# A change to a kernel

A Trainium2 kernel in raw Bass. Each change is traced through the code before it is run; then its result is given, and at the end why.

## The inputs

From the reference program:

~~~python
D_MODEL = 1024
BATCH = 1
SEQ = 512
DEPTH = 1
HEAD_DIM = 64
N_HEADS_MOBA = 8
N_HEADS_DSA = 8
ROT_DIM = HEAD_DIM // 4
ROPE_THETA = 500000.0
MOBA_BLOCK = 256
MOBA_TOPK = 3
MOBA_Q_CHUNK = 16
IDX_HEADS = 8
IDX_DIM = 64
DSA_TOPK_MAX = 256
DSA_Q_CHUNK = 64
N_GROUPS = 4
EXPERTS_PER_GROUP = 8
N_EXPERTS = N_GROUPS * EXPERTS_PER_GROUP
EXPERT_TOPK = 2
D_EXPERT = 512
MOE_ROWS = 256
PLE_DIM = 256
RMS_EPS = 1e-6
A_W = N_HEADS_MOBA * HEAD_DIM
B_W = N_HEADS_DSA * HEAD_DIM
IQ_W = IDX_HEADS * IDX_DIM
IN_SPLITS = (A_W, A_W, A_W, B_W, B_W, B_W, IQ_W, IDX_DIM, IDX_HEADS, D_MODEL, D_MODEL)
IN_COLS = sum(IN_SPLITS)
kernel_name = "hybrid_moba_dsa_hiermoe_ple"
_drawn_inputs = setup_inputs
def setup_inputs(seed: int = 0) -> dict:
    key = jax.random.key(seed)
    ks = jax.random.split(key, 20)
    f32 = jnp.float32
    nrm = lambda k, shape, fan_in: jax.random.normal(k, shape, f32) * (fan_in ** -0.5)
    gain = lambda k: 1.0 + 0.05 * jax.random.normal(k, (DEPTH, D_MODEL), f32)
    return {
        "x": jax.random.normal(ks[0], (BATCH, SEQ, D_MODEL), f32),
        "p": jax.random.normal(ks[1], (DEPTH, BATCH, SEQ, PLE_DIM), f32),
        "g_attn": gain(ks[2]),
        "w_in": nrm(ks[3], (DEPTH, D_MODEL, IN_COLS), D_MODEL),
        "w_br_a": nrm(ks[4], (DEPTH, A_W, D_MODEL), A_W),
        "w_br_b": nrm(ks[5], (DEPTH, B_W, D_MODEL), B_W),
        "w_out": nrm(ks[6], (DEPTH, D_MODEL, D_MODEL), D_MODEL),
        "g_ffn": gain(ks[7]),
        "w_grp": nrm(ks[8], (DEPTH, D_MODEL, N_GROUPS), D_MODEL),
        "b_grp": 0.01 * jax.random.normal(ks[9], (DEPTH, N_GROUPS), f32),
        "w_rt": nrm(ks[10], (DEPTH, D_MODEL, N_EXPERTS), D_MODEL),
        "b_rt": 0.01 * jax.random.normal(ks[11], (DEPTH, N_EXPERTS), f32),
        "w_gate": nrm(ks[12], (DEPTH, N_EXPERTS, D_MODEL, D_EXPERT), D_MODEL),
        "w_up": nrm(ks[13], (DEPTH, N_EXPERTS, D_MODEL, D_EXPERT), D_MODEL),
        "w_down": nrm(ks[14], (DEPTH, N_EXPERTS, D_EXPERT, D_MODEL), D_EXPERT),
        "g_ple": gain(ks[15]),
        "w_ple_gate": nrm(ks[16], (DEPTH, D_MODEL, D_MODEL), D_MODEL),
        "w_ple_proj": nrm(ks[17], (DEPTH, PLE_DIM, D_MODEL), PLE_DIM),
        "g_final": 1.0 + 0.05 * jax.random.normal(ks[18], (D_MODEL,), f32),
    }
def setup_inputs(seed=0):
    import zlib
    import numpy as np
    out = dict(_drawn_inputs(seed))
    spreads = {}
    factors = {'b_grp': 11.523, 'b_rt': 4.321, 'g_ple': 6.316}
    for name, (base, spread) in spreads.items():
        noise = np.random.default_rng([zlib.crc32(name.encode()), seed]).standard_normal(out[name].shape)
        drawn = base * np.exp(spread * noise) if base else spread * noise
        out[name] = __import__('jax').numpy.asarray(drawn.astype(out[name].dtype))
    for name, factor in factors.items():
        out[name] = (out[name] * factor).astype(out[name].dtype)
    return out
~~~

## The kernel

This version passes the check below. Parts that the changes do not touch are left out, as marked.

~~~python
import numpy as np
import concourse.bass as bass
from concourse import mybir
ALU = mybir.AluOpType
ACT = mybir.ActivationFunctionType
AX = mybir.AxisListType
F32 = mybir.dt.float32
I32 = mybir.dt.int32
F32R = mybir.dt.float32r
P = 128
S = 512
D = 1024
NT = S // P
KD = D // P
HD = 64
NH = 8
AW = NH * HD
ROT = HD // 4
HALF = ROT // 2
THETA = 500000.0
DSA_TOPK = min(256, S // 4)
NG, EPG = 4, 8
NE = NG * EPG
FE = 512
PLE = 256
EPS = 1e-6
NEG = -1.0e30
MARK = -3.0e38
CH = NT
HALF_W = 2048
RAW, RAW_E = 4, 6
SPLIT, SPLIT_E = 3, 4
AHEAD = 2
FIRST = 64
NOVER = 4 * S // (P + 1)
OOB = 1 << 20
IN_OFF = dict(qa=0, ka=AW, va=2 * AW, qb=3 * AW, kb=4 * AW, vb=5 * AW, iq=6 * AW,
              ix=7 * AW, ga=7 * AW + HD + NH, gb=7 * AW + HD + NH + D)
CONST_COLS = {}
_at = 0
for _name, _n in (("ident", P), ("before", P), ("causal", 2 * P * (NT + 1) // 2), ("cos", NT * NH * HALF),
                  ("sin", NT * NH * HALF), ("ones", P), ("desc_group", NT * NG), ("desc_expert", NT * NE),
                  ("four_e", NT * NE), ("token", NT), ("code", 1), ("limit", 1), ("places", 16)):
    CONST_COLS[_name] = (_at, _at + _n)
    _at += _n
NCONST = _at
def constants():
    c = np.zeros((P, NCONST), np.float32)
    def put(name, value):
        a, b = CONST_COLS[name]
        c[:, a:b] = np.asarray(value, np.float32).reshape(P, b - a)
    row = np.arange(P)
    put("ident", np.eye(P))
    put("before", row[:, None] < row[None, :])
    causal = np.zeros((P, P * (NT + 1)), np.float32)
    causal[:, P * NT:] = np.where(row[None, :] <= row[:, None], 0.0, NEG)
    put("causal", causal)
    inv = (1.0 / (np.float32(THETA) ** (np.arange(0, ROT, 2, dtype=np.float32) / np.float32(ROT)))).astype(np.float32)
    ang = np.arange(S, dtype=np.float32)[:, None] * inv[None, :]
    for name, f in (("cos", np.cos), ("sin", np.sin)):
        t = f(ang).reshape(NT, P, 1, HALF).transpose(1, 0, 2, 3)
        put(name, np.broadcast_to(t, (P, NT, NH, HALF)))
    put("ones", np.ones((P, P)))
    put("desc_group", np.broadcast_to(NG - np.arange(NG), (P, NT, NG)))
    put("desc_expert", np.broadcast_to(NE - np.arange(NE), (P, NT, NE)))
    put("four_e", np.broadcast_to(CH * np.arange(NE), (P, NT, NE)))
    put("token", np.arange(NT)[None, :] * P + row[:, None])
    put("code", row)
    put("limit", np.where(row % CH == 0, FIRST, P * (row % CH)))
    put("places", np.broadcast_to(np.arange(16), (P, 16)))
    return c
def attention_steps(branch):
    units = [(h, t) for h in range(NH) for t in range(NT)]
    out = []
    for u in range(len(units) + 3):
        if 2 <= u < len(units):
            out.append(("scores", branch, u))
        if 2 <= u < len(units) + 2:
            out.append(("turn_p", branch, u - 2))
        if u >= 3:
            out.append(("pv", branch, u - 3))
    return out
def front_steps():
    z = lambda name: [("z", name, i) for i in range(1 if name == "ix" else 2)]
    turn = lambda name, n: [("turn", name, c) for c in range(n)]
    rel = lambda t: [("rel", t, h) for h in range(NH)]
    st = turn("h", KD)
    st += z("iq") + [("rope", "iq", 0)] + z("ix")
    st += z("qa")[:1] + [("ix_back", 0, 0), ("rope", "ix", 0)] + turn("iq", NT) + turn("ix", 1) + rel(1)
    st += z("qa")[1:] + [("rope", "qa", 0)] + rel(2)
    st += z("ka")[:1] + rel(3) + z("ka")[1:] + [("rope", "ka", 0)] + turn("qa", NT)
    rounds = [("topk", r, 0) for r in range(DSA_TOPK // 8)]
    for n, w in enumerate(z("va") + z("qb") + z("kb")):
        if w == ("z", "kb", 1):
            st += [("scores", "a", 0), ("scores", "a", 1)]
        st += [w] + rounds[3 * n:3 * n + 3]
        if n == 0:
            st += turn("ka", NT)
        if w == ("z", "qb", 1):
            st += [("rope", "qb", 0)]
    st += [("select", 0, 0), ("rope", "kb", 0)]
    st += attention_steps("a")
    st += turn("qb", NT) + turn("kb", NT) + z("vb")[:1] + [("scores", "b", 0), ("scores", "b", 1)] + z("vb")[1:]
    st += attention_steps("b")
    st += turn("oa", NT) + turn("ob", NT)
    for n in range(2):
        for x in "ab":
            st += [("gate_" + x, n, 0), ("gate_" + x, n, 1)]
            if (n, x) == (1, "b"):
                st += turn("merged", KD)[:NT]
            st += [("branch_" + x, n, 0)]
    st += turn("merged", KD)[NT:] + [("out", 0, 0), ("out", 0, 1)] + turn("p", PLE // P)
    st += [("out", 1, 0), ("out", 1, 1), ("norm", "ffn", 0)] + turn("h2", KD) + [("router", 0, 0)]
    return st
def back_steps():
    st = [("ple_proj", n, 0) for n in range(2)]
    st += [("norm", "ple", 0)] + [("turn", "h3", c) for c in range(KD)]
    st += [("ple_gate", n, i) for n in range(2) for i in range(2)]
    st += [("norm", "final", 0)]
    return st
FRONT, BACK = front_steps(), back_steps()
WEIGHTS = ("z", "gate_a", "gate_b", "branch_a", "branch_b", "out", "ple_gate", "ple_proj")
N_EXP = 6 * NE
HALVES = [s for s in FRONT if s[0] in WEIGHTS]
N_FRONT = len(HALVES)
TAIL = [s for s in BACK if s[0] in WEIGHTS]
HALF_OF = {s: n for n, s in enumerate(HALVES)}
HALF_OF.update({s: N_FRONT + N_EXP + n for n, s in enumerate(TAIL)})
N_ALL = N_FRONT + N_EXP + len(TAIL)
LAST_OF = {"z": 1, "gate_a": 1, "gate_b": 1, "branch_a": 0, "branch_b": 0, "out": 1, "ple_gate": 1, "ple_proj": 0}
def last_half(s):
    return s[2] == (0 if s[1] == "ix" else LAST_OF[s[0]])
def place_banks():
    where, uses = {}, [0] * 8
    turns = rels = outs = 0
    for s in FRONT + BACK:
        kind = s[0]
        if kind in ("rope", "topk", "select", "norm"):
            continue
        if kind in WEIGHTS:
# ... lines 141 to 154 left out
        elif kind == "rel":
            b = 6 + rels % 2
            rels += 1
        elif kind == "scores":
            b = s[2] % 3
        elif kind == "turn_p":
            b = 4 + s[2] % 2
        elif kind == "pv":
            b = 6 + s[2] % 2
        elif kind == "ix_back":
# ... lines 165 to 170 left out
BANK = place_banks()
GATES = [(s[0], s[1], t) for s in FRONT + BACK if s[0] in ("gate_a", "gate_b", "ple_gate") and s[2] for t in range(NT)]
BRANCHES = [(s[0], s[1], t) for s in FRONT + BACK if s[0] in ("branch_a", "branch_b", "ple_proj") for t in range(NT)]
ROPES = ["iq", "ix", "qa", "ka", "qb", "kb"]
STAGE = {name: n % 2 for n, name in enumerate(ROPES)}
SPLIT_TURNS = ("h", "oa", "ob", "merged", "h2", "h3", "p")
ROW_TURNS = ("h", "merged", "h2", "h3")
def tile_and_half(a, i):
    return (i % NT, i // NT) if a == "merged" else (i // 2, i % 2)
def raw_turn(n):
    if n < N_FRONT:
        return n % RAW, 0, n // RAW + 1
    m = n - N_FRONT
    if m < N_EXP:
        k = m % RAW_E
        return ((N_FRONT + k) % RAW if k < RAW else k), 1, m // RAW_E + 1
    return raw_turn(N_FRONT + (m - N_EXP) % RAW)[0], 2, (m - N_EXP) // RAW + 1
def raw_before(n):
    if n < N_FRONT + RAW:
        return n - RAW
    m = n - N_FRONT
    if m < N_EXP:
        return n - RAW_E
    return N_FRONT + N_EXP - RAW_E + m - N_EXP if m < N_EXP + RAW else n - RAW
def split_slot(n):
    if n < N_FRONT:
        return n % SPLIT
    m = n - N_FRONT
    if m < N_EXP:
        return (N_FRONT + m % SPLIT_E) % SPLIT if m % SPLIT_E < SPLIT else SPLIT
    return split_slot(N_FRONT + (m - N_EXP) % SPLIT)
def split_before(n):
    if n < N_FRONT + SPLIT:
        return n - SPLIT
    m = n - N_FRONT
    if m < N_EXP:
        return n - SPLIT_E
    return N_FRONT + N_EXP - SPLIT_E + m - N_EXP if m < N_EXP + SPLIT else n - SPLIT
assert N_EXP % RAW_E == 0 and N_EXP % SPLIT_E == 0 and 12 % RAW_E == 0 and 12 % SPLIT_E == 0
def layer_kernel(nc, x, p, g_attn, w_in, w_br_a, w_br_b, w_out, g_ffn, w_grp, b_grp, w_rt, b_rt,
                 w_gate, w_up, w_down, g_ple, w_ple_gate, w_ple_proj, g_final, const, out):
    K = 1024
# ... lines 213 to 221 left out
    def sb(name, region, shape, dt=F32, skip=0):
        return nc.alloc_sbuf_tensor_at(name, shape, dt, offset=start[region] + skip)
    misc_at = [0]
    def tiny(name, shape, dt=F32):
        n = 4 * int(np.prod(shape[1:]))
        at = misc_at[0]
        misc_at[0] += (n + 31) // 32 * 32
        assert misc_at[0] <= size["misc"], name
        return nc.alloc_sbuf_tensor_at(name, shape, dt, offset=start["misc"] + at)
    def sem(name):
        return nc.alloc_semaphore(name)
# ... lines 233 to 244 left out
    stage_z = sb("z_chunks", "stage", [P, 2, NT, AW])[:]
    act_hi = sb("act_hi", "hi", [P, KD, S], F32R)
    act_lo = sb("act_lo", "lo", [P, KD, S], F32R)
    qt = sb("qt", "qk", [P, NT, S])[:]
    kt_ = sb("kt", "qk", [P, NT, S], skip=8 * K)[:]
    v_sb = sb("v", "v", [P, NT, AW])[:]
    rope_t = sb("rope_t", "rope", [P, NT, NH, 2 * ROT])
    work = sb("work", "work", [P, 9 * P])
    o_sb = {"a": sb("o_a", "o", [P, NT, AW])[:], "b": sb("o_b", "o", [P, NT, AW], skip=8 * K)[:]}
    iqt = sb("iqt", "o", [P, NT, S], skip=8 * K)[:]
    ikt = sb("ikt", "ik", [P, S])
    small = sb("small", "small", [P, 6, S])
    ot_hi = {x_: sb(f"ot_{x_}_hi", "qk", [P, NT, S], F32R, skip=8 * K * n)[:] for n, x_ in enumerate("ab")}
    ot_lo = {x_: sb(f"ot_{x_}_lo", "v", [P, NT, S], F32R, skip=8 * K * n)[:] for n, x_ in enumerate("ab")}
    xres = sb("x_after", "o", [P, NT, D])[:]
    squares = sb("squares", "o", [P, NT, D])[:]
    rt = sb("rt", "work", [P, 8 * NT * NE])
    xg = sb("xg", "stage", [P, 2, D])[:]
    y_sb = sb("y", "stage", [P, 2, D], skip=8 * K)[:]
    xt_hi = sb("xt_hi", "hi", [P, KD * P], F32R, skip=8 * K)[:]
    xt_lo = sb("xt_lo", "hi", [P, KD * P], F32R, skip=12 * K)[:]
    assert 2 * FIRST == P
    ht_hi = sb("ht_hi", "lo", [P, FE // P, P], F32R, skip=8 * K)[:]
    ht_lo = sb("ht_lo", "lo", [P, FE // P, P], F32R, skip=10 * K)[:]
    y_in = sb("y_in", "qk", [P, 2, 2 * D])[:]
    proj_sb = sb("ple_projected", "v", [P, 2, NT, 512])[:]
    assert size["v"] + size["rope"] + size["work"] >= 16 * K
    pin = sb("p_rows", "v", [P, NT, PLE])[:]
    pt_hi = sb("pt_hi", "v", [P, 2, S], F32R, skip=4 * K)[:]
    pt_lo = sb("pt_lo", "v", [P, 2, S], F32R, skip=8 * K)[:]
    iws = tiny("iws", [P, NT, NH])
    m8 = tiny("m8", [P, NT, 8])
    stat = tiny("stat", [P, 24])
    eps = tiny("eps", [P, 1])
    nm = tiny("nm", [P, 4])
    rs = tiny("rs", [P, 4])
    ri = tiny("ri", [P, 4])
    br = tiny("br", [P, NG + NE])
    table = tiny("table", [P, NE * CH + 2 * CH, 4], I32)
    row_of = tiny("row_of", [P, 2, 4], I32)
    pair_of = tiny("pair_of", [P, 2, 4], I32)
    rs_small = tiny("rs_small", [P, 32 * NT])
    rows = tiny("rows", [P, 2 * NT, 4], I32)
    dest = tiny("dest", [P, 2 * NT], I32)
    over_f = tiny("over_f", [P, 32])
    over = tiny("over", [P, 32], I32)
    wr = sb("wr", "ik", [P, KD, NG + NE])
    wr_hi = tiny("wr_hi", [P, KD, NG + NE], F32R)
    wr_lo = tiny("wr_lo", [P, KD, NG + NE], F32R)
    logits = small[:, 4, 0:NT * (NG + NE)].rearrange("p (t k) -> p t k", t=NT)
    member = rt[:, 4 * NT * NE:5 * NT * NE].rearrange("p (t e) -> p t e", t=NT)
    member_wide = small[:, 3, :].rearrange("p (t k) -> p t k", t=NT)
    score_at = {1: 0, 2: 2 * P, 3: 5 * P}
    def score(t):
        return work[:, score_at[t]:score_at[t] + (t + 1) * P]
    def turn_dst(s):
        _, a, i = s
        if a == "ix":
            return ikt[:]
        if a in ("iq", "qa", "qb", "ka", "kb"):
            return {"iq": iqt, "qa": qt, "qb": qt, "ka": kt_, "kb": kt_}[a][:, i, :]
        if a in ROW_TURNS:
            t, h = tile_and_half(a, i)
            return [v[:, 4 * h:4 * h + 4, t * P:(t + 1) * P] for v in (act_hi, act_lo)]
        hi, lo = {"oa": (ot_hi["a"], ot_lo["a"]), "ob": (ot_hi["b"], ot_lo["b"]), "p": (pt_hi, pt_lo)}[a]
        return hi[:, i, :], lo[:, i, :]
    def c(name):
        a, b = CONST_COLS[name]
        return cst[:, a:b]
    def c4(name, k):
        return c(name).rearrange("p (t k) -> p t k", k=k)
    ident = c("ident")
    psum = nc.alloc_psum_tensor("psum", [P, 8, S], F32)
    bank = [psum[:, b, :] for b in range(8)]
    h2_d = nc.dram_tensor("h2_rows", [S, D], F32, kind="Internal").ap()
    pairs_d = nc.dram_tensor("pair_rows", [2 * S, D], F32, kind="Internal").ap()
    table_d = nc.dram_tensor("slot_table", [P * NE * CH, 4], I32, kind="Internal").ap()
# ... lines 322 to 335 left out
    roped, pool_chain, dve_chain = sem("roped"), sem("pool_chain"), sem("dve_chain")
    acc_done = sem("acc_done")
    max_done, mark_done, selected = sem("max_done"), sem("mark_done"), sem("selected")
    exp_done = sem("exp_done")
    x_back, h2_out = sem("x_back"), sem("h2_out")
    ngmax_done, gexp_done, e2_done = sem("ngmax_done"), sem("gexp_done"), sem("e2_done")
# ... lines 342 to 354 left out
    def claim(pe, step):
        b, n = BANK[step]
        if n > 1:
            pe.wait_ge(bank_drained[b], n - 1)
        return bank[b]
    def filled(eng, step):
        b, n = BANK[step]
        eng.wait_ge(bank_filled[b], n)
        return bank[b]
    def drained(eng, step):
        b, n = BANK[step]
        eng.wait_ge(bank_drained[b], n)
    def tile_of(s, t):
        return (s[0], s[1], "tile", t)
    def half_view(buf, n, k):
        w = HD + NH if n == HALF_OF[("z", "ix", 0)] else HALF_W // 4
        return buf[:, 0:k * w].rearrange("p (k n) -> p k n", k=k)
    def tiles_in(s):
        return KD if s[1] == "ix" else PLE // P if s[0] == "ple_proj" else 4
    def columns_of(n):
        if n == HALF_OF[("z", "ix", 0)]:
            return KD * (HD + NH)
        return HALF_W // 2 if n in (HALF_OF[("ple_proj", 0, 0)], HALF_OF[("ple_proj", 1, 0)]) else HALF_W
    def x_turns(n_rows):
        return psum[:, 0:2, :].rearrange("p b (k s) -> p (b k) s", k=4)[:, :, 0:n_rows]
    def h_turns(n_rows):
        return bank[4].rearrange("p (k s) -> p k s", k=FE // P)[:, :, 0:n_rows]
    def split_high(act, n, i=0):
        b, group, turns = raw_turn(n)
        act.wait_ge(raw_loaded[group][b], 16 * turns + 16 * (12 // RAW_E) * i)
        if split_before(n) == N_FRONT - 1:
            filled(act, ("out", 1, "tile", NT - 1))
        elif split_before(n) >= (0 if n < N_FRONT + SPLIT else N_FRONT):
            act.wait_ge(half_started, split_before(n) + 2 + 12 * i)
        elif n >= N_FRONT:
            for t in range(NT):
                filled(act, ("branch_b", 1, "tile", t))
        w = columns_of(n)
        act.copy(w_hi_at[split_slot(n)][:, 0:w], raw_at[b][:, 0:w]).then_inc(hi_done, 1)
    def split_low(dve, n, i=0):
        dve.wait_ge(hi_done, n + 1 + 12 * i)
        w, k = columns_of(n), split_slot(n)
        dve.tensor_tensor(w_lo_at[k][:, 0:w], raw_at[raw_turn(n)[0]][:, 0:w], w_hi_at[k][:, 0:w].bitcast(F32),
                          ALU.subtract).then_inc(lo_done, 1)
    def xt_view(v, b, n_rows):
        return v[:, b * KD * n_rows:(b + 1) * KD * n_rows].rearrange("p (k s) -> p k s", k=KD)
    EXPERT_HALVES = ("up0", "up1", "gate0", "gate1", "down0", "down1")
    LAST_HALVES = ("up0", "up1", "down0", "down1")
    OVER_HALVES = ("gate0", "gate1", "up0", "up1", "down0", "down1")
    BASE_E = N_FRONT + 2
    def wait_for(eng, sem_, value):
        if not isinstance(value, int) or value > 0:
            eng.wait_ge(sem_, value)
    def unit(u):
        return u // NT, u % NT
    BR = {"a": 0, "b": 1}
    NU = NH * NT
    block = nc.Block()
    block.__enter__()
    @block.sync
    def _(sp):
        w_in_v = w_in[0].rearrange("(k p) n -> p k n", p=P)
        x_v = x[0].rearrange("(t p) d -> p t d", p=P)
        by_rows = lambda w: w.rearrange("(k p) n -> p k n", p=P)
        def load(n, src, i=0):
            before = raw_before(n)
            if before >= (0 if n < N_FRONT + RAW else N_FRONT):
                sp.wait_ge(lo_done, before + 1 + 12 * i)
                if not isinstance(i, int):
                    sp.sem_inc(sp_steps, 1)
            elif n >= N_FRONT:
                sp.wait_ge(logits_t, 1)
            w = columns_of(n)
            k = src.shape[1]
            b, group, _ = raw_turn(n)
            sp.dma_start(raw_at[b][:, 0:w].rearrange("p (k n) -> p k n", k=k), src).then_inc(raw_loaded[group][b], 16)
        def source(s):
            kind, a, i = s
            if kind == "z":
                if a == "ix":
                    return w_in_v[:, :, IN_OFF[a]:IN_OFF[a] + HD + NH]
                return w_in_v[:, 4 * i:4 * i + 4, IN_OFF[a]:IN_OFF[a] + 512]
            if kind in ("gate_a", "gate_b"):
                off = IN_OFF["g" + kind[-1]] + 512 * a
                return w_in_v[:, 4 * i:4 * i + 4, off:off + 512]
            w = {"branch_a": w_br_a, "branch_b": w_br_b, "out": w_out, "ple_gate": w_ple_gate, "ple_proj": w_ple_proj}[kind]
            k = tiles_in(s)
            return by_rows(w[0])[:, k * i:k * (i + 1), a * 512:(a + 1) * 512]
        sp.dma_start(stage_tok[:, 0], x_v[:, 0]).then_inc(x_in[0], 16)
        sp.dma_start(gain[:], g_attn[0:1, :].partition_broadcast(P)).then_inc(gain_in, 16)
# ... lines 445 to 454 left out
        def expert_source(name, e):
            what, h = name[:-1], int(name[-1])
            v = views[what][e]
            return v[:, :, h * 512:(h + 1) * 512] if what == "down" else v[:, 4 * h:4 * h + 4, :]
        def load_expert(e0, i=0):
            e = e0 + 2 * i
            names = EXPERT_HALVES if e0 != NE - 1 else LAST_HALVES
            for r, name in enumerate(names):
                load(BASE_E + 6 * e0 + r, expert_source(name, e + 1 if name.startswith("gate") else e), i)
# ... lines 464 to 507 left out
    def _(pe):
        def transposes(step, views):
            ps = claim(pe, step)
            for n, v in enumerate(views):
                mm = pe.transpose(ps[0:v.shape[1], n * P:(n + 1) * P], v, ident)
            mm.then_inc(bank_filled[BANK[step][0]], 1)
        def product(ps, pairs):
            for n, (a, b) in enumerate(pairs):
                mm = pe.matmul(ps, a, b, start=(n == 0), stop=(n == len(pairs) - 1))
            return mm
        def three(ps, left, right, first, last):
            ops = [(left[0], right[0]), (left[1], right[0]), (left[0], right[1])]
            mms = [pe.matmul(ps, a, b, start=first and n == 0, stop=last and n == 2) for n, (a, b) in enumerate(ops)]
            return mms[0], mms[2]
# ... lines 522 to 538 left out
        def front_step(s):
# ... lines 540 to 542 left out
            if kind == "turn":
# ... lines 544 to 549 left out
                elif a == "oa" and i == 0:
                    drained(pe, ("pv", "a", NU - 1))
                elif a == "ob" and i == 0:
                    drained(pe, ("pv", "b", NU - 1))
                    drained(pe, ("pv", "b", NU - 2))
                elif a == "merged":
                    pe.wait_ge(merged_done, i + 1)
# ... lines 557 to 561 left out
                elif a in ("oa", "ob"):
                    views = [o_sb[a[1]][:, t, i * P:(i + 1) * P] for t in range(NT)]
                elif a == "p":
                    views = [pin[:, t, i * P:(i + 1) * P] for t in range(NT)]
# ... lines 566 to 568 left out
            elif kind == "z":
# ... lines 570 to 572 left out
                if a != "ix":
                    half_product(s, (act_hi, act_lo), 4 * i)
                    return
                n, w = HALF_OF[s], HD + NH
                pe.wait_ge(lo_done, n + 1)
                parts = [half_view(v[split_slot(n)], n, KD) for v in (w_hi_at, w_lo_at)]
# ... lines 579 to 584 left out
            elif kind == "ix_back":
                pe.wait_ge(ix_t, 2)
                ps, w = claim(pe, s), HD + NH
                for t in range(NT):
                    mm = pe.transpose(ps[:, t * w:(t + 1) * w], small[0:w, 5, t * P:(t + 1) * P], ident[0:w, 0:w])
                mm.then_inc(bank_filled[BANK[s][0]], 1)
            elif kind == "rel":
# ... lines 592 to 596 left out
                ps = claim(pe, s)
                lo = HD * (h % 2)
                pe.matmul(ps[:, 0:(t + 1) * P], iqt[lo:lo + HD, h // 2, t * P:(t + 1) * P],
                          ikt[lo:lo + HD, 0:(t + 1) * P], start=True, stop=True
                          ).then_inc(bank_filled[BANK[s][0]], 1)
            elif kind == "scores":
                h, t = unit(i)
                if i == 0:
                    for cc in range(NT):
                        drained(pe, ("turn", "q" + a, cc))
                        drained(pe, ("turn", "k" + a, cc))
                ps = claim(pe, s)
                lo = HD * (h % 2)
                pe.matmul(ps[:, 0:(t + 1) * P], qt[lo:lo + HD, h // 2, t * P:(t + 1) * P],
                          kt_[lo:lo + HD, h // 2, 0:(t + 1) * P], start=True, stop=True
                          ).then_inc(bank_filled[BANK[s][0]], 1)
            elif kind == "turn_p":
                h, t = unit(i)
                pe.wait_ge(exp_done, NU * BR[a] + i + 1)
                transposes(s, [small[:, 2 + i % 2, j * P:(j + 1) * P] for j in range(t + 1)])
            elif kind == "pv":
                h, t = unit(i)
                if i == 0:
                    for tt in range(NT):
                        drained(pe, ("z", "v" + a, "tile", tt))
                drained(pe, ("turn_p", a, i))
                ps = claim(pe, s)
                mm = product(ps[:, 0:HD], [(small[:, 4 + i % 2, j * P:(j + 1) * P], v_sb[:, j, h * HD:(h + 1) * HD])
                                           for j in range(t + 1)])
                mm.then_inc(bank_filled[BANK[s][0]], 1)
# ... lines 627 to 679 left out
        def turn_rows(b, done, n_rows=FIRST):
            pe.sem_inc(pe_steps, 1)
            for k in range(KD):
                mm = pe.transpose(x_turns(n_rows)[:, k, :], xg[0:n_rows, b, k:D:KD], ident[0:n_rows, 0:n_rows])
            mm.then_inc(done, 1)
        def turn_hidden(done, n_rows=FIRST):
            pe.sem_inc(pe_steps, 1)
            for k in range(FE // P):
                mm = pe.transpose(h_turns(n_rows)[:, k, :], small[0:n_rows, 1, k * P:(k + 1) * P],
                                  ident[0:n_rows, 0:n_rows])
            mm.then_inc(done, 1)
# ... lines 691 to 706 left out
        def half_at(name, n, b, i=0):
            pe.wait_ge(lo_done, n + 1 + 12 * i)
            return expert_half(name, b, split_slot(n), half_started)
# ... lines 710 to 767 left out
    def _(act):
        def projected():
            for m in range(2):
                for t in range(NT):
                    tile = ("ple_proj", m, "tile", t)
                    filled(act, ("ple_proj", 1, "tile", NT - 1))
                    act.copy(proj_sb[:, m, t, :], filled(act, tile)).then_inc(bank_drained[BANK[tile][0]], 1)
        def square(n, t, junk):
# ... lines 776 to 786 left out
            if n and t == 0:
                before = {1: "merged", 2: "h2", 3: "h3"}[n]
                for k in range(KD):
                    filled(act, ("turn", before, k))
            act.activation(junk[:, t], (stage_tok if n == 0 else xres)[:, t], ACT.Square, accum_out=stat[:, t:t + 1]
                           ).then_inc(sumsq, 1)
        def square_root(n, t):
            act.wait_ge(sumsq, NT * n + t + 1)
            act.activation(stat[:, 4 + t:5 + t], stat[:, t:t + 1], ACT.Sqrt, scale=1.0 / D, bias=eps[:, 0:1]
                           ).then_inc(root, 1)
        def step(s):
# ... lines 798 to 820 left out
            elif kind == "z":
                if not last_half(s):
                    return
                if a == "ix":
                    act.wait_ge(ix_t, 1)
                    act.copy(small[0:HD + NH, 5, :], bank[7][0:HD + NH, :]).then_inc(ix_t, 1)
                    return
                if a in ROPES and ROPES.index(a) >= 2:
# ... lines 829 to 838 left out
            elif kind == "ix_back":
                v = filled(act, s)[:, 0:NT * (HD + NH)].rearrange("p (t k) -> p t k", t=NT)
                act.copy(stage_z[:, 1, :, 0:HD], v[:, :, 0:HD])
                act.copy(stage_z[:, 1, :, HD:2 * HD], v[:, :, 0:HD])
                act.activation(iws[:], v[:, :, HD:HD + NH], ACT.Copy, scale=float(np.float32(NH ** -0.5))
                               ).then_inc(bank_drained[BANK[s][0]], 1)
            elif kind == "router":
                act.wait_ge(logits_t, 1)
                act.copy(small[0:NG + NE, 5, :], bank[1][0:NG + NE, :]).then_inc(logits_t, 1)
            elif kind in ("gate_a", "gate_b", "ple_gate"):
                if not last_half(s):
                    return
                for t in range(NT):
                    ps, b = filled(act, tile_of(s, t)), BANK[tile_of(s, t)][0]
                    if (kind, a) == ("ple_gate", 1):
                        act.wait_ge(ple_added, t + 1)
                    elif GATES.index((kind, a, t)) >= NT:
                        kk, aa, tt = BRANCHES[GATES.index((kind, a, t)) - NT]
                        drained(act, (kk, aa, "tile", tt))
                    act.activation(small[:, t, :], ps[:], ACT.Sigmoid).then_inc(bank_drained[b], 1)
                    if (kind, a) == ("ple_gate", 1) and t:
                        square(3, t - 1, stage_tok)
            elif kind == "rel":
                n = (a - 1) * NH + i
                ps = filled(act, s)
                b = BANK[s][0]
                if n >= 2:
                    act.wait_ge(acc_done, n - 1)
                act.activation(small[:, n % 2, 0:(a + 1) * P], ps[:, 0:(a + 1) * P], ACT.Relu, scale=HD ** -0.5
                               ).then_inc(bank_drained[b], 1)
            elif kind == "scores":
                h, t = unit(i)
                n = NU * BR[a] + i
                drained(act, s)
                if i >= 2:
                    filled(act, ("turn_p", a, i - 2))
                act.activation(small[:, 2 + i % 2, 0:(t + 1) * P], small[:, i % 2, 0:(t + 1) * P], ACT.Exp,
                               bias=nm[:, i % 4:i % 4 + 1], scale=-1.0, accum_out=rs[:, i % 4:i % 4 + 1]
                               ).then_inc(exp_done, 1)
            elif kind == "turn_p":
                if i % 2:
                    return
                h, t = unit(i)
                b = BANK[s][0]
                ps = filled(act, s)
                if i >= 2:
                    filled(act, ("pv", a, i - 2))
                act.copy(small[:, 4 + i % 2, 0:(t + 1) * P], ps[:, 0:(t + 1) * P]).then_inc(bank_drained[b], 1)
        act.wait_ge(eps_set, 1)
        for t in range(NT):
            square(0, t, squares)
            square_root(0, t)
        act.dma_start(br[:, 0:NG], b_grp[0:1, :].partition_broadcast(P)).then_inc(small_in, 16)
        act.dma_start(br[:, NG:NG + NE], b_rt[0:1, :].partition_broadcast(P)).then_inc(small_in, 16)
        for s in FRONT:
            if s == ("turn", "oa", 0):
                act.wait_ge(normed, NT)
                act.dma_start(gain[:], g_ffn[0:1, :].partition_broadcast(P)).then_inc(gain_in, 16)
            if s == ("scores", "a", 0):
                filled(act, ("rel", NT - 1, NH - 1))
                act.dma_start(wr[:, :, 0:NG], w_grp[0].rearrange("(k p) n -> p k n", p=P)).then_inc(small_in, 16)
                act.dma_start(wr[:, :, NG:NG + NE], w_rt[0].rearrange("(k p) n -> p k n", p=P)).then_inc(small_in, 16)
            if s == ("turn", "oa", 0):
                act.wait_ge(small_in, 64)
                act.copy(wr_hi[:], wr[:]).then_inc(wr_split, 1)
            if s == ("out", 0, 0):
                for t in range(NT):
                    filled(act, ("branch_b", 1, "tile", t))
                act.dma_start(pin, p[0, 0].rearrange("(t p) d -> p t d", p=P)).then_inc(p_in, 16)
            if s == ("router", 0, 0):
                split_high(act, N_FRONT + 2)
                split_high(act, N_FRONT + 3)
            if s == ("gate_a", 0, 0):
# ... lines 912 to 925 left out
        for t in range(NT):
            ins = act.activation(rs_small[:, 4 * NT + NG * t:4 * NT + NG * (t + 1)], logits[:, t, 0:NG], ACT.Exp,
                                 bias=rs_small[:, t:t + 1], accum_out=rs_small[:, NT + t:NT + t + 1])
        ins.then_inc(gexp_done, 1)
        act.wait_ge(e2_done, 1)
# ... lines 931 to 934 left out
        def rows_high(b, done, n_rows=FIRST):
            act.copy(xt_view(xt_hi, b, n_rows), x_turns(n_rows)).then_inc(done, 1)
        def silu(done, n_rows=FIRST):
            act.activation(small[0:n_rows, 0, :], bank[2][0:n_rows, :], ACT.Silu).then_inc(done, 1)
        def hidden_high(done, n_rows=FIRST):
            act.copy(ht_hi[:, :, 0:n_rows], h_turns(n_rows)).then_inc(done, 1)
        def weigh(b, done, n_rows=FIRST):
            act.activation(y_sb[0:n_rows, b], psum[0:n_rows, 5:7, :].rearrange("p b s -> p (b s)"), ACT.Copy,
                           scale=pair_of[0:n_rows, b, 2:3].bitcast(F32)).then_inc(done, 1)
        act.wait_ge(x_turned, 1)
        rows_high(0, xt_hi_done)
# ... lines 946 to 1010 left out
    def _(dve):
        chain = [0]
        def link(ins):
            chain[0] += 1
            ins.then_inc(dve_chain, 1)
            dve.wait_ge(dve_chain, chain[0])
        def norm(n, src, t):
            dve.wait_ge(root, NT * n + t + 1)
            ms, sq, v, y, a, inv = (stat[:, 4 * k + t:4 * k + t + 1] for k in range(6))
            dve.tensor_scalar(v, ms, 1.0 / D, EPS, ALU.mult, ALU.add)
            link(dve.reciprocal(y, sq))
            link(dve.tensor_tensor(a, y, y, ALU.mult))
            link(dve.tensor_tensor(a, a, v, ALU.mult))
            link(dve.tensor_scalar(a, a, -0.5, 1.5, ALU.mult, ALU.add))
            link(dve.tensor_tensor(inv, a, y, ALU.mult))
            if t == 0:
                dve.wait_ge(gain_in, 16 * (n + 1))
            dve.scalar_tensor_tensor(out=stage_tok[:, t], in0=src[:, t], scalar=inv, in1=gain[:],
                                     op0=ALU.mult, op1=ALU.mult).then_inc(normed, 1)
        def step(s):
            kind, a, i = s
# ... lines 1032 to 1049 left out
            if kind == "select":
                select()
                return
            b = BANK[s][0] if s in BANK else None
            if kind == "turn":
                if a not in SPLIT_TURNS:
# ... lines 1056 to 1063 left out
            elif kind == "rel":
                t, h = a, i
                n = (t - 1) * NH + h
                w = (t + 1) * P
                drained(dve, s)
                if n == 0:
                    dve.wait_ge(const_in, 16)
                if h == 0:
                    base = c("causal")[:, (NT - t) * P:(NT + 1) * P]
                else:
                    base = score(t)
                    dve.wait_ge(acc_done, n)
                dve.scalar_tensor_tensor(out=score(t), in0=small[:, n % 2, 0:w], scalar=iws[:, t, h:h + 1],
                                         in1=base, op0=ALU.mult, op1=ALU.add).then_inc(acc_done, 1)
            elif kind == "scores":
                h, t = unit(i)
                w = (t + 1) * P
                n = NU * BR[a] + i
                ps = filled(dve, s)
                if i >= 2:
                    dve.wait_ge(exp_done, n - 1)
                bias = score(t) if a == "b" and t else c("causal")[:, (NT - t) * P:(NT + 1) * P]
                dve.tensor_tensor_reduce(out=small[:, i % 2, 0:w], in0=ps[:, 0:w], in1=bias, scale=-HD ** -0.5,
                                         scalar=3.0e38, op0=ALU.add, op1=ALU.min, accum_out=nm[:, i % 4:i % 4 + 1]
                                         ).then_inc(bank_drained[b], 1)
            elif kind == "turn_p":
                if not i % 2:
                    return
                h, t = unit(i)
                ps = filled(dve, s)
                if i >= 2:
                    filled(dve, ("pv", a, i - 2))
                dve.tensor_copy(small[:, 4 + i % 2, 0:(t + 1) * P], ps[:, 0:(t + 1) * P]).then_inc(bank_drained[b], 1)
            elif kind == "pv":
                h, t = unit(i)
                link(dve.reciprocal(ri[:, i % 4:i % 4 + 1], rs[:, i % 4:i % 4 + 1]))
                ps = filled(dve, s)
                dve.tensor_scalar(o_sb[a][:, t, h * HD:(h + 1) * HD], ps[:, 0:HD], ri[:, i % 4:i % 4 + 1], None, ALU.mult
                                  ).then_inc(bank_drained[b], 1)
            elif kind in ("branch_a", "branch_b"):
                gate = "gate_" + kind[-1]
                for t in range(NT):
                    tile = tile_of(s, t)
                    drained(dve, (gate, a, "tile", t))
                    ps, b = filled(dve, tile), BANK[tile][0]
                    dst = stage_tok[:, t, a * 512:(a + 1) * 512]
                    if kind == "branch_a":
                        dve.tensor_tensor(dst, small[:, t, :], ps[:], ALU.mult).then_inc(bank_drained[b], 1)
                    else:
                        tmp = small[:, 4 + t % 2, :]
                        dve.tensor_tensor(tmp, small[:, t, :], ps[:], ALU.mult).then_inc(bank_drained[b], 1)
                        drained(dve, tile)
                        drained(dve, ("branch_a", a, "tile", t))
                        dve.tensor_tensor(dst, dst, tmp, ALU.add).then_inc(merged_done, 1)
            elif kind == "out":
                if not last_half(s):
                    return
                for t in range(NT):
                    tile = tile_of(s, t)
                    ps, b = filled(dve, tile), BANK[tile][0]
                    dve.wait_ge(x_back, 16)
                    dst = xres[:, t, a * 512:(a + 1) * 512]
                    dve.tensor_tensor(dst, dst, ps[:], ALU.add).then_inc(bank_drained[b], 1)
                    if a and t:
                        norm(1, xres, t - 1)
            elif kind == "ple_gate":
                if not last_half(s):
                    return
                for t in range(NT):
                    drained(dve, ("ple_proj", a, "tile", t))
                    drained(dve, ("ple_gate", a, "tile", t))
                    link(dve.tensor_tensor(small[:, t, :], small[:, t, :], proj_sb[:, a, t, :], ALU.mult))
                    dst = xres[:, t, a * 512:(a + 1) * 512]
                    dve.tensor_tensor(dst, dst, small[:, t, :], ALU.add).then_inc(ple_added, 1)
        n_turned = [0]
        def topk_round(r):
            if r == 0:
                dve.wait_ge(acc_done, (NT - 1) * NH)
            for t in range(1, NT):
                if r:
                    dve.wait_ge(mark_done, (NT - 1) * (r - 1) + t)
                dve.max(m8[:, t, :], score(t)).then_inc(max_done, 1)
            for t in range(1, NT):
                dve.wait_ge(max_done, (NT - 1) * r + t)
                dve.match_replace(score(t), m8[:, t, :], score(t), MARK).then_inc(mark_done, 1)
        def select():
            for t in range(1, NT):
                dve.wait_ge(mark_done, (NT - 1) * (DSA_TOPK // 8 - 1) + t)
                dve.tensor_scalar(score(t), score(t), 0.9 * MARK, NEG, ALU.is_gt, ALU.mult).then_inc(selected, 1)
            dve.wait_ge(selected, NT - 1)
        def route():
            def small_col(n):
                return rs_small[:, n * NT:(n + 1) * NT]
            def spread(v, k):
                return v.unsqueeze(2).to_broadcast([P, NT, k])
            def first_largest(dst, src, top, desc, k, tmp):
                link(dve.tensor_reduce(top, src, AX.X, ALU.max))
                link(dve.tensor_tensor(tmp, src, spread(top, k), ALU.is_equal))
                link(dve.tensor_tensor(tmp, tmp, desc, ALU.mult))
                link(dve.tensor_reduce(small_col(9), tmp, AX.X, ALU.max))
                link(dve.tensor_tensor(dst, tmp, spread(small_col(9), k), ALU.is_equal))
            def block_(n, k=NE):
                return rt[:, n * NT * NE:n * NT * NE + NT * k].rearrange("p (t k) -> p t k", t=NT)
# ... lines 1167 to 1174 left out
            first_largest(group, logits[:, :, 0:NG], gmax, c4("desc_group", NG), NG, block_(7, NG))
            dve.tensor_scalar(small_col(0), gmax, -1.0, None, ALU.mult).then_inc(ngmax_done, 1)
            link(dve.tensor_scalar(pen, group, -1.0, -NEG, ALU.add, ALU.mult))
            for g in range(NG):
                ins = dve.tensor_tensor(masked[:, :, g * EPG:(g + 1) * EPG],
# ... lines 1180 to 1182 left out
            first_largest(m1, masked, v1, c4("desc_expert", NE), NE, tmp)
            link(dve.scalar_tensor_tensor(out=masked, in0=m1, scalar=NEG, in1=masked, op0=ALU.mult, op1=ALU.add))
            first_largest(m2, masked, v2, c4("desc_expert", NE), NE, tmp)
            dve.tensor_tensor(small_col(2), v2, v1, ALU.subtract).then_inc(e2_done, 1)
# ... lines 1187 to 1192 left out
            dve.wait_ge(gexp_done, 2)
            link(dve.tensor_scalar(small_col(12), small_col(3), 1.0, None, ALU.add))
            link(dve.reciprocal(small_col(13), small_col(12)))
            link(dve.reciprocal(small_col(14), small_col(1)))
            wv = [rows[:, k * NT:(k + 1) * NT, 2].bitcast(F32) for k in range(2)]
            link(dve.tensor_tensor(wv[0], small_col(13), small_col(14), ALU.mult))
            link(dve.tensor_tensor(wv[1], wv[0], small_col(3), ALU.mult))
            for k in range(2):
                dve.tensor_copy(rows[:, k * NT:(k + 1) * NT, 0], c("token"))
                link(dve.tensor_scalar(rows[:, k * NT:(k + 1) * NT, 1], c("token"), 2.0, float(k), ALU.mult, ALU.add))
            dve.wait_ge(rank_done, 1)
            nec = NE * CH
            both = lambda v: v.unsqueeze(1).to_broadcast([P, 2] + list(v.shape[1:]))
            chosen = rt[:, NT * NE:3 * NT * NE].rearrange("p (k t e) -> p k t e", k=2, t=NT)
            tmp2 = rt[:, 5 * NT * NE:7 * NT * NE].rearrange("p (k t e) -> p k t e", k=2, t=NT)
            rank, chunk, at = (rs_small[:, n * NT:(n + 2) * NT] for n in (16, 18, 20))
            link(dve.tensor_tensor(tmp2, chosen, both(bank[1][:, 0:NT * NE].rearrange("p (t e) -> p t e", t=NT)), ALU.mult))
            link(dve.tensor_reduce(rank.rearrange("p (k t) -> p k t", k=2), tmp2, AX.X, ALU.add))
            link(dve.tensor_tensor(tmp2, chosen, both(c4("four_e", NE)), ALU.mult))
            link(dve.tensor_reduce(at.rearrange("p (k t) -> p k t", k=2), tmp2, AX.X, ALU.add))
            link(dve.tensor_scalar(chunk, rank, float(P), None, ALU.is_ge))
            for cc in range(2, CH):
                link(dve.scalar_tensor_tensor(out=chunk, in0=rank, scalar=float(cc * P), in1=chunk,
                                              op0=ALU.is_ge, op1=ALU.add))
            link(dve.scalar_tensor_tensor(out=at, in0=rank, scalar=float(nec), in1=at, op0=ALU.mult, op1=ALU.add))
            link(dve.scalar_tensor_tensor(out=at, in0=chunk, scalar=float(1 - P * nec), in1=at, op0=ALU.mult, op1=ALU.add))
            link(dve.tensor_copy(dest[:], at))
            dve.sem_inc(rows_ready, 1)
# ... lines 1221 to 1223 left out
            link(dve.tensor_copy(over_f[:, 1:2], bank[3][:, 0:1]))
            dve.tensor_scalar(over_f[:, 8:24], c("places"), over_f[:, 1:2], over_f[:, 0:1], ALU.is_equal, ALU.mult
                              ).then_inc(member_f, 1)
            dve.wait_ge(list_done, 2)
# ... lines 1228 to 1244 left out
        def rows_low(b, done, n_rows=FIRST):
            dve.tensor_tensor(xt_view(xt_lo, b, n_rows), x_turns(n_rows), xt_view(xt_hi, b, n_rows).bitcast(F32),
                              ALU.subtract).then_inc(done, 1)
        def hidden(done, n_rows=FIRST):
            dve.tensor_tensor(small[0:n_rows, 1, :], small[0:n_rows, 0, :], bank[3][0:n_rows, :], ALU.mult
                              ).then_inc(done, 1)
        def hidden_low(done, n_rows=FIRST):
            dve.tensor_tensor(ht_lo[:, :, 0:n_rows], h_turns(n_rows), ht_hi[:, :, 0:n_rows].bitcast(F32), ALU.subtract
                              ).then_inc(done, 1)
# ... lines 1254 to 1304 left out
    def _(pool):
        chain = [0]
        def link(ins):
            chain[0] += 1
            ins.then_inc(pool_chain, 1)
            pool.wait_ge(pool_chain, chain[0])
        def rope(name):
            heads = 2 if name == "ix" else NH
            z = stage_z[:, STAGE[name]].rearrange("p t (h d) -> p t h d", d=HD)[:, :, 0:heads]
            x1, x2 = z[:, :, :, 0:HALF], z[:, :, :, HALF:ROT]
            cos, sin = (c(n).rearrange("p (t h d) -> p t h d", t=NT, h=NH)[:, :, 0:heads] for n in ("cos", "sin"))
            part = [rope_t[:, :, 0:heads, k * HALF:(k + 1) * HALF] for k in range(4)]
            for step in [("ix_back", 0, 0)] if name == "ix" else [("z", name, "tile", t) for t in range(NT)]:
                drained(pool, step)
            for k, (xx, f) in enumerate(((x1, cos), (x2, sin), (x2, cos), (x1, sin))):
                link(pool.tensor_tensor(part[k], xx, f, ALU.mult))
            link(pool.tensor_tensor(x1, part[0], part[1], ALU.subtract))
            link(pool.tensor_tensor(x2, part[2], part[3], ALU.add))
# ... lines 1323 to 1333 left out
        for n in range(2 * NT):
            pool.indirect_dma_start(out=table_d, out_offset=bass.IndirectOffsetOnAxis(ap=dest[:, n:n + 1], axis=0),
                                    in_=rows[:, n, :], in_offset=None, bounds_check=P * NE * CH - 1,
                                    oob_is_err=False).then_inc(table_written, 16)
        def gather(b, done, n_rows=FIRST):
            pool.sem_inc(pool_steps, 1)
            pool.indirect_dma_start(out=xg[0:n_rows, b], out_offset=None, in_=h2_d,
                                    in_offset=bass.IndirectOffsetOnAxis(ap=row_of[0:n_rows, b, 0:1], axis=0),
                                    bounds_check=S - 1, oob_is_err=False).then_inc(done, 16)
        def scatter(b, done, n_rows=FIRST):
            pool.sem_inc(pool_steps, 1)
            pool.indirect_dma_start(out=pairs_d,
                                    out_offset=bass.IndirectOffsetOnAxis(ap=pair_of[0:n_rows, b, 1:2], axis=0),
                                    in_=y_sb[0:n_rows, b], in_offset=None,
                                    bounds_check=2 * S - 1, oob_is_err=False).then_inc(done, 16)
        pool.wait_ge(table_in, 16)
# ... lines 1350 to 1377 left out
        with pool.If(n_over > 0):
            with pool.Fori(0, NOVER) as i:
                with pool.If(i < n_over):
# ... lines 1381 to 1391 left out
                    pool.sem_inc(ov["pool_end"], 1)
    block.__exit__(None, None, None)
_INS = ["x", "p", "g_attn", "w_in", "w_br_a", "w_br_b", "w_out", "g_ffn", "w_grp", "b_grp", "w_rt", "b_rt",
        "w_gate", "w_up", "w_down", "g_ple", "w_ple_gate", "w_ple_proj", "g_final"]
def kernel(**inputs):
# ... lines 1397 to 1400 left out
    for name in _INS:
        a = np.ascontiguousarray(inputs[name])
        arrays[f"in_{name}"] = a
        args.append(nc.dram_tensor(f"in_{name}", a.shape, mybir.dt.from_np(a.dtype), kind="ExternalInput").ap())
    arrays["constants"] = constants()
    args.append(nc.dram_tensor("constants", (P, NCONST), F32, kind="ExternalInput").ap())
    out = nc.dram_tensor("out", (1, S, D), F32, kind="ExternalOutput").ap()
# ... lines 1408 to 1411 left out
~~~

## The check

Each version is built for the chip and then run in the instruction-level simulator with its race detector on. The run must end, and the outputs must be finite and agree with the reference within bounds. A version can fail by a data race, a semaphore race, a deadlock, NaN or inf, wrong values, a read of memory that it has not written, or a refusal by the build. The simulator fills memory that was never written with NaN and refuses most reads of bytes that still belong to an earlier tile. The race detector takes semaphore waits and drains, with what follows from them, as order. Queue order serves between TensorE's matmuls and transposes, except in the row-tile case below; on another engine it does not order a compute instruction's write after an earlier compute instruction's read, whatever the distance. It also counts as data races, when nothing orders them, two engines on one PSUM bank and 32-partition quadrant, reads included; two matmuls from different row tiles of one tiling mode into one bank and quadrant; and two Pool instructions in which different Q7 cores both read or both write the same 16 partitions, the cores being counted from each operand's start partition. A wait on an engine's compute instruction covers its earlier compute instructions. Most reads of SBUF or PSUM bytes last written under another tensor's name are refused, padding included.

## Change 1, to the kernel above

~~~diff
--- before.py
+++ after.py
@@ -69,16 +69,20 @@
     put("limit", np.where(row % CH == 0, FIRST, P * (row % CH)))
     put("places", np.broadcast_to(np.arange(16), (P, 16)))
     return c
+def unit(u):
+    pair, t, odd = u // (2 * NT), u // 2 % NT, u % 2
+    return 2 * pair + odd, t
 def attention_steps(branch):
-    units = [(h, t) for h in range(NH) for t in range(NT)]
+    n_pairs = NH * NT // 2
+    both = lambda kind, n: [(kind, branch, 2 * n), (kind, branch, 2 * n + 1)]
     out = []
-    for u in range(len(units) + 3):
-        if 2 <= u < len(units):
-            out.append(("scores", branch, u))
-        if 2 <= u < len(units) + 2:
-            out.append(("turn_p", branch, u - 2))
-        if u >= 3:
-            out.append(("pv", branch, u - 3))
+    for n in range(n_pairs + 2):
+        if 1 <= n < n_pairs:
+            out += both("scores", n)
+        if 1 <= n <= n_pairs:
+            out += both("turn_p", n - 1)
+        if n >= 2:
+            out += both("pv", n - 2)
     return out
 def front_steps():
     z = lambda name: [("z", name, i) for i in range(1 if name == "ix" else 2)]
@@ -277,8 +281,8 @@
     stat = tiny("stat", [P, 24])
     eps = tiny("eps", [P, 1])
     nm = tiny("nm", [P, 4])
-    rs = tiny("rs", [P, 4])
-    ri = tiny("ri", [P, 4])
+    rs = tiny("rs", [P, 8])
+    ri = tiny("ri", [P, 8])
     br = tiny("br", [P, NG + NE])
     table = tiny("table", [P, NE * CH + 2 * CH, 4], I32)
     row_of = tiny("row_of", [P, 2, 4], I32)
@@ -405,8 +409,6 @@
     def wait_for(eng, sem_, value):
         if not isinstance(value, int) or value > 0:
             eng.wait_ge(sem_, value)
-    def unit(u):
-        return u // NT, u % NT
     BR = {"a": 0, "b": 1}
     NU = NH * NT
     block = nc.Block()
@@ -873,7 +875,7 @@
                 if i >= 2:
                     filled(act, ("turn_p", a, i - 2))
                 act.activation(small[:, 2 + i % 2, 0:(t + 1) * P], small[:, i % 2, 0:(t + 1) * P], ACT.Exp,
-                               bias=nm[:, i % 4:i % 4 + 1], scale=-1.0, accum_out=rs[:, i % 4:i % 4 + 1]
+                               bias=nm[:, i % 4:i % 4 + 1], scale=-1.0, accum_out=rs[:, i % 8:i % 8 + 1]
                                ).then_inc(exp_done, 1)
             elif kind == "turn_p":
                 if i % 2:
@@ -1096,9 +1098,10 @@
                 dve.tensor_copy(small[:, 4 + i % 2, 0:(t + 1) * P], ps[:, 0:(t + 1) * P]).then_inc(bank_drained[b], 1)
             elif kind == "pv":
                 h, t = unit(i)
-                link(dve.reciprocal(ri[:, i % 4:i % 4 + 1], rs[:, i % 4:i % 4 + 1]))
+                dve.wait_ge(exp_done, NU * BR[a] + i + 1)
+                link(dve.reciprocal(ri[:, i % 8:i % 8 + 1], rs[:, i % 8:i % 8 + 1]))
                 ps = filled(dve, s)
-                dve.tensor_scalar(o_sb[a][:, t, h * HD:(h + 1) * HD], ps[:, 0:HD], ri[:, i % 4:i % 4 + 1], None, ALU.mult
+                dve.tensor_scalar(o_sb[a][:, t, h * HD:(h + 1) * HD], ps[:, 0:HD], ri[:, i % 8:i % 8 + 1], None, ALU.mult
                                   ).then_inc(bank_drained[b], 1)
             elif kind in ("branch_a", "branch_b"):
                 gate = "gate_" + kind[-1]
~~~

### Trace

1. The hunks, in order.
   - `unit(u)` moves to module level and changes: `pair, t, odd = u // 8, u // 2 % 4, u % 2`, head `2 * pair + odd`. It reindexes qt, kt_, v_sb, o_sb and every width `(t + 1) * P`.
   - `attention_steps` emits pairs of scores, turn_p and pv. This touches the order on banks 0-2, 4-5 and 6-7 and on their semaphores.
   - `rs` and `ri` become [P, 8].
   - The local `unit` is removed.
   - The exp `accum_out` goes to `rs[i % 8]`.
   - pv on VectorE gains a wait on `exp_done` and uses slot `i % 8` of rs and ri.

2. Mapping. With NT = 4 and NH = 8: u=0 is (0,0), u=1 is (1,0), u=2 is (0,1), u=7 is (1,3), u=8 is (2,0), u=30 is (6,3), u=31 is (7,3). Each (h, t) occurs once in 32. The engines shown using units (PE scores, turn_p, pv; ACT scores, turn_p; VectorE scores, turn_p, pv) all call `unit(i)`, so the widths agree per unit. Module-level `unit` uses NT, which is defined above it, and the calls inside `layer_kernel` resolve to it once the local def is gone. It closes.

3. Step list. `n_pairs` = 16, n runs 0..17. n=0 emits nothing. n=1: scores 2,3; turn_p 0,1. n=2: scores 4,5; turn_p 2,3; pv 0,1. n=8: scores 16,17; turn_p 14,15; pv 12,13. n=16: turn_p 30,31; pv 28,29. n=17: pv 30,31. Scores 0 and 1 come from `front_steps` before it. Every unit appears once per kind, in ascending order, so `place_banks` (partly left out) still gives each of these a key, and the printed bank rules depend only on `s[2]`.

4. Does any step wait on something later? Take PE at step n.
   - Scores 2n claims the bank of unit 2n-3, and 2n+1 that of 2n-2. VectorE drains both by step n-1, after `exp_done` for units 2n-5 and 2n-4.
   - turn_p 2n-2 and 2n-1 wait for exps 2n-2 and 2n-1, which are ACT step n-1. Their banks 4 and 5 need turn_p 2n-4 (ACT, step n-1) and 2n-3 (VectorE, step n-1).
   - pv 2n-4 and 2n-3 need those same two drains, and banks 6 and 7 from pv 2n-6 and 2n-5 (VectorE, step n-1).
   So PE at step n needs only earlier steps from the others.

5. ACT at step n: exp 2n waits for scores 2n drained and turn_p 2n-2 filled; exp 2n+1 waits likewise with turn_p 2n-1; copy 2n-2 waits for pv 2n-4 filled. All of these are PE or VectorE step n. VectorE at step n: scores 2n and 2n+1 wait for exps 2n-2 and 2n-1 (ACT step n-1), so they do not depend on ACT step n. turn_p 2n-1 waits for pv 2n-3 filled (PE step n); pv 2n-4 waits for exp_done unit 2n-4, long past. There is no cycle. First trip n=1: the `i >= 2` guards drop the pv waits for turn_p 0 and 1. Last trip: turn_p 30 and 31 wait for pv 28 and 29, issued at n=16 on PE after both transposes, and those transposes need only turn_p 28 and 29 drained at n=15. It closes.

6. Row tiles. Adjacent units now use lo = 0 and lo = 64, so their K=64 matmuls may overlap in the array; the Trainium skill's PSUM page says two row tiles may not write one bank at once. Which units share a bank? `b = s[2] % 3`: 2n and 2n+1 never match. Units i and i+3 share a bank and have opposite parity, so opposite row tiles. `claim` waits `bank_drained[b] >= n - 1`, and that drain is VectorE's `tensor_tensor_reduce`, which waited on the earlier matmul's own increment. That is a semaphore path, not queue order. Scores 2, bank 2, follows whatever earlier step used that bank through the same claim. It closes.

7. `rs` slots. ACT exp i overwrites the sum of unit i-8, read by VectorE's reciprocal at pv i-8. For i = 2n, ACT does `drained(act, s)` on scores 2n, a VectorE instruction of step n. VectorE's queue before it holds pv 2n-6 and 2n-5 of step n-1, so reciprocal 2n-8 is covered. Example: exp 16 (n=8) writes slot 0; scores 16 drained covers pv 10 and 11, hence pv 8. With 4 slots, exp 16 would overwrite unit 12, whose pv is at n=8 after scores 16; the widening removes exactly that. For 2n+1, unit 2n-7 is pv of step n-2. At the branch change, slots 0 and 1 of `b` follow pv a 24 and 25 in VectorE order, covered by the drain of scores b 0 and 1.

8. Is `rs` complete when read? `dve.wait_ge(exp_done, NU * BR[a] + i + 1)`: for b, i = 31 it is 32 + 32 = 64, the total number of exps. Only ACT increments it, in order. It closes.

9. `ri` slots: reciprocal i writes after the `tensor_scalar` of i-8 read, on the same engine, where queue order does not serve. The `link` of reciprocal i-7 increments `dve_chain` and waits for it; that instruction follows the `tensor_scalar` of i-8, so the wait covers the read. The read after the write in unit i is also held by `link`.

10. Other rotating buffers.
   - `small[:, i % 2]` and `nm[i % 4]`: VectorE writes i after exp i-2, which covers reads i-2 and i-4.
   - `small[:, 2 + i % 2]`: ACT waits for turn_p i-2 filled before rewriting.
   - `small[:, 4 + i % 2]`: the copier waits for pv i-2 filled.
   For i < 2 in branch b, VectorE passes pv a 31, whose new wait is exp_done 32, and scores b 0 filled lies after pv a 31 on PE. So the rewrites of `small[:, 0..1]` and, through the drain, `small[:, 2..3]` are ordered; turn_p b 0 and 1 filled order 4 and 5.

11. Unit 1 is now t = 0: width 128, bias causal instead of `score(1)`. No column beyond `(t + 1) * P` of the same unit is read by exp, transpose, copy or pv, so there is no unwritten read. For later units in b, `score(t)` was finished by `select`, which waits on `selected`.

12. Space: `tiny` rounds to 32 bytes; [P,4] fp32 is 16 → 32 and [P,8] is 32 → 32. No offset in misc moves.

13. Consumers: `turn oa` waits for pv a 31, `turn ob` for pv b 31 and 30; both remain the last pv instructions on VectorE, covering all o_sb writes. qt, kt_ and v_sb for branch b are rewritten from PE fills issued after the last scores and pv of a; the waits in the left-out parts of `front_step` and `step` cannot be examined.

14. Weighing: no fault was met. The riskiest new access is the exp's write to `rs[i % 8]` ahead of VectorE's reciprocal, closed by `drained(act, s)` with pv i-8 earlier in that queue; next is the row-tile pair, closed by `claim`. The forecast is a pass, with the left-out lines as the residual doubt.

Verdict before the run: it passes the check (chance of passing: 91 in 100).

### Result

The version passed the check. It also gave the right result on a Trainium2 chip.

## Why change 1 passed

A near version failed with a data race:

~~~text
RaceCondition: Single-core race (core 0)
READ(rs_95) without proper synchronization with prior op WRITE(rs_95) which is Activation instruction #106, but this READ is only synchronized with Activation instructions through #105.
Prior Instruction I-4342 : ACT Activation wait:S[bank_filled_4]>=11 out=[dt.float32@small_71_set+1024:[[3072, 128], [1, 384]], dt.float32@rs_95_set:[[4, 128], [1, 1]]] in=[dt.float32@small_71_set:[[3072, 128], [1, 384]], dt.float32@nm_94_set:[[4, 128], [1, 1]], -1, 0] func=ActivationFunctionType.Exp  update:S[exp_done]++1
[cut]
~~~

From that version to this one:

~~~diff
--- before.py
+++ after.py
@@ -282,6 +282,6 @@
     eps = tiny("eps", [P, 1])
     nm = tiny("nm", [P, 4])
-    rs = tiny("rs", [P, 4])
-    ri = tiny("ri", [P, 4])
+    rs = tiny("rs", [P, 8])
+    ri = tiny("ri", [P, 8])
     br = tiny("br", [P, NG + NE])
     table = tiny("table", [P, NE * CH + 2 * CH, 4], I32)
@@ -876,5 +876,5 @@
                     filled(act, ("turn_p", a, i - 2))
                 act.activation(small[:, 2 + i % 2, 0:(t + 1) * P], small[:, i % 2, 0:(t + 1) * P], ACT.Exp,
-                               bias=nm[:, i % 4:i % 4 + 1], scale=-1.0, accum_out=rs[:, i % 4:i % 4 + 1]
+                               bias=nm[:, i % 4:i % 4 + 1], scale=-1.0, accum_out=rs[:, i % 8:i % 8 + 1]
                                ).then_inc(exp_done, 1)
             elif kind == "turn_p":
@@ -1099,7 +1099,8 @@
             elif kind == "pv":
                 h, t = unit(i)
-                link(dve.reciprocal(ri[:, i % 4:i % 4 + 1], rs[:, i % 4:i % 4 + 1]))
+                dve.wait_ge(exp_done, NU * BR[a] + i + 1)
+                link(dve.reciprocal(ri[:, i % 8:i % 8 + 1], rs[:, i % 8:i % 8 + 1]))
                 ps = filled(dve, s)
-                dve.tensor_scalar(o_sb[a][:, t, h * HD:(h + 1) * HD], ps[:, 0:HD], ri[:, i % 4:i % 4 + 1], None, ALU.mult
+                dve.tensor_scalar(o_sb[a][:, t, h * HD:(h + 1) * HD], ps[:, 0:HD], ri[:, i % 8:i % 8 + 1], None, ALU.mult
                                   ).then_inc(bank_drained[b], 1)
             elif kind in ("branch_a", "branch_b"):
~~~

The riskiest place is the rs slot. In the paired order the reciprocal of unit 2n-4 runs in step n, after VectorE's scores of units 2n and 2n+1. The exp of unit 2n follows that scores reduction on ACT.

With four slots, units 2n and 2n-4 share a column, and nothing orders the new `accum_out` after the old sum is read. The message fits: the Exp writes rs column 0 at width 384, so t = 2 with an even unit. Likely it is unit 4 against the reciprocal of unit 0, since that is the first such overlap. The read is covered through Activation #105, likely the turn_p 0 copy, but not through #106.

With `rs[:, i % 8:i % 8 + 1]`, exp 2n overwrites unit 2n-8, whose pv ran in step n-2. `drained(act, s)` on scores 2n covers that read. The old kernel got by with four slots because pv u-4 preceded scores u on VectorE.

The added `exp_done` wait is not what removes this overlap: turn_p fills already covered the read unit's own exp, and the wait for that unit does not reach exp 2n. The deciding rule, from the check's text and the message, is that a read and a write on different engines need a wait path.

The trace in hindsight. The forecast was right. Step 7 decided it: it gave the four-slot overlap, "exp 16 would overwrite unit 12, whose pv is at n=8 after scores 16", and the covered eight-slot distance; the near run shows this kind of overlap.

Step 5 is false in "those transposes need only turn_p 28 and 29 drained at n=15": turn_p 30 and 31 also wait for `exp_done` 31 and 32 in branch a. Those exps belong to n=15, so no cycle follows.

Steps 3 and 13 rested partly on left-out lines, in `place_banks`, `front_step` and `step`; the pass settles those doubts for the simulator, and the chip gave the right result.

To carry over. When a reordering moves a consumer later than the next producer's start, recount every rotating slot from the new issue order: the slot count must exceed the distance between the unit being written and the oldest unit not yet read, with a wait covering the read of the unit whose slot is overwritten.
